# A change to a kernel

A Trainium2 kernel in raw Bass. Each change is traced through the code before it is run; then its result is given, and at the end why.

## The inputs

From the reference program:

~~~python
D_MODEL = 1024
BATCH = 1
SEQ = 512
DEPTH = 2
N_A_LAYERS = DEPTH // 2
N_B_LAYERS = DEPTH - N_A_LAYERS
GDN_HEADS = 8
GDN_DK = 128
GDN_DV = 128
D_QK = GDN_HEADS * GDN_DK
D_VA = GDN_HEADS * GDN_DV
GDN_CONV_CH = 2 * D_QK + D_VA
GDN_IN = 2 * D_QK + 2 * D_VA + 2 * GDN_HEADS
CONV_WIDTH = 4
CHUNK = 64
MLA_HEADS = 8
Q_LORA = 512
KV_LORA = 256
D_NOPE = 128
D_ROPE = 64
D_V = 128
ROPE_THETA = 10000.0
Q_BLOCK = 128
N_EXPERTS = 64
TOP_K = 8
N_GROUPS = 8
TOPK_GROUPS = 4
D_EXPERT = 256
D_SHARED = 256
ROUTED_SCALE = 2.5
EXPERT_BLOCK = 128
DN_ALPHA = (2 * DEPTH) ** 0.25
DN_BETA = (8 * DEPTH) ** -0.25
EPS = 1e-6
LN_EPS = 1e-5
F32 = jnp.float32
kernel_name = 'yoco_gdn_mla_moe_deepnorm'
~~~

The reference program's inputs, by name, type and shape:

~~~text
x: float32 [1, 512, 1024]
a_w_in: float32 [1, 1024, 4112]
a_conv_w: float32 [1, 4, 3072]
a_A_log: float32 [1, 8]
a_dt_bias: float32 [1, 8]
a_onorm_w: float32 [1, 128]
a_w_out: float32 [1, 1024, 1024]
b_w_dq: float32 [1, 1024, 512]
b_qnorm_w: float32 [1, 512]
b_w_uq: float32 [1, 512, 1536]
b_w_o: float32 [1, 1024, 1024]
kv_w_dkv: float32 [1024, 320]
kv_norm_w: float32 [256]
kv_w_ukv: float32 [256, 2048]
ln1_g: float32 [2, 1024]
ln1_b: float32 [2, 1024]
ln2_g: float32 [2, 1024]
ln2_b: float32 [2, 1024]
moe_w_router: float32 [2, 1024, 64]
moe_router_bias: float32 [2, 64]
moe_w_gate: float32 [2, 64, 1024, 256]
moe_w_up: float32 [2, 64, 1024, 256]
moe_w_down: float32 [2, 64, 256, 1024]
moe_ws_gate: float32 [2, 1024, 256]
moe_ws_up: float32 [2, 1024, 256]
moe_ws_down: float32 [2, 256, 1024]
~~~

## The kernel

This version passes the check below. Parts that the changes do not touch are left out, as marked.

~~~python
from contextlib import ExitStack
import numpy as np
import concourse.bass as bass
from concourse import mybir
F32 = mybir.dt.float32
F32R = mybir.dt.float32r
U32 = mybir.dt.uint32
I32 = mybir.dt.int32
ALU = mybir.AluOpType
ACT = mybir.ActivationFunctionType
AX = mybir.AxisListType
P = 128
T = 512
TT = T // P
D = 1024
KD = D // P
H = 8
HG = 4
CONV = 4
N_QKV = 3 * H
# ... lines 21 to 28 left out
GROUPS = 8
# ... lines 30 to 33 left out
SLOTS_IN_RING = 12
# ... lines 35 to 37 left out
UNIT = 2048
# ... lines 39 to 43 left out
CH_GU = 4
# ... lines 45 to 47 left out
EPS = 1e-6
LN_EPS = 1e-5
NEG = -3.0e38
SUB = 32
QUADS = P // SUB
# ... lines 53 to 73 left out
        self.sem, self.base = sem, 0
def build(nc, a, out):
    ctx = ExitStack()
    with ctx:
# ... lines 78 to 85 left out
        bank = [ctx.enter_context(nc.psum_tensor(f"bank{i}", [P, 512], F32)) for i in range(8)]
# ... lines 87 to 90 left out
        ring, ring_r = sb_both("ring", [P, SLOTS_IN_RING, UNIT])
# ... lines 92 to 94 left out
        ident = const[:, C_ID, :]
# ... lines 96 to 99 left out
        def heads(ap):
            return ap.rearrange("p (h q) -> p h q", q=P)
# ... lines 102 to 115 left out
        qkv_ready = sem("qkv_ready")
        qkv_w_hi = sem("qkv_w_hi")
        qkv_w_lo = sem("qkv_w_lo")
# ... lines 119 to 138 left out
        def flat(w):
# ... lines 140 to 207 left out
        def loaded(n):
            slot, turn_no, _ = place[n]
            done = sum(1 for m in in_slot[slot][:turn_no] if not isinstance(m, tuple))
            return slot_loaded[slot].sem, LOADED * (done + 1)
# ... lines 212 to 217 left out
        def load_units(sp, lo, hi):
            for n in range(lo, hi):
                view, width, _, _ = units[n]
                if slot_free(n):
                    used, value = slot_free(n)
                    sp.wait_ge(used.sem, value)
# ... lines 224 to 247 left out
        def act_copy_transposed(act, tt):
            for half in range(2):
                n = 2 * tt + half
                act.wait_ge(tr_ready.sem, tr_ready.base + n + 1)
                nc.scalar.copy(hT[:, half * 4:half * 4 + 4, tt * P:(tt + 1) * P], heads(bank[n % 2][:, :])).then_inc(tr_copied.sem, 1)
# ... lines 253 to 262 left out
        def act_rows(act, tt):
            for half in range(2):
                n = 2 * tt + half
                act.wait_ge(hT_ready.sem, hT_ready.base + n + 1)
                nc.scalar.copy(hT[:, half * 4:half * 4 + 4, tt * P:(tt + 1) * P], heads(bank[6 + half][:, :])).then_inc(hT_copied.sem, 1)
# ... lines 268 to 289 left out
        def dve_layer_norm(v, tt, stats, gain, bias):
# ... lines 291 to 299 left out
            nc.vector.scalar_tensor_tensor(out=r, in0=r, scalar=s[:, 14:15], in1=bias[:, :], op0=ALU.mult, op1=ALU.add).then_inc(ln_done.sem, 1)
# ... lines 301 to 317 left out
        SYSTEMS = TT * H
        BLOCK = SUB * SYSTEMS
# ... lines 320 to 323 left out
        lower = ring[:, 9, 0:BLOCK].rearrange("p (i j) -> p i j", j=SUB)
        solved = ring[:, 9, BLOCK:2 * BLOCK].rearrange("p (i c) -> p i c", c=SUB)
        X_sys, Y_sys = ring[:, 8, 0:BLOCK], ring[:, 9, 0:BLOCK]
        X_packed = ring[:, 8, BLOCK:2 * BLOCK].rearrange("p (c m) -> p c m", m=SYSTEMS)
        Y_packed = ring[:, 9, BLOCK:2 * BLOCK].rearrange("p (i m) -> p i m", m=SYSTEMS)
        sdec = ring[:, 8, 0:H * P].rearrange("p (h q) -> p h q", q=P)
        o_sq8 = ring[:, 9, 0:H * P].rearrange("p (h q) -> p h q", q=P)
        def quad(b):
            return slice(SUB * b, SUB * b + SUB)
        proj = ExitStack()
        w_ab = sb("w_ab", [P, KD, 2 * H], scope=proj)
        conv_rows = sb("conv_rows", [CONV * N_QKV, P], scope=proj)
        conv_w = sb("conv_w", [P, CONV, N_QKV], scope=proj)
# ... lines 337 to 340 left out
        squares = conv_out
        hT_h = sb("hT_h", [P, KD, T], F32R, scope=proj)
        hT_l = sb("hT_l", [P, KD, T], F32R, scope=proj)
        qkv_h = sb("qkv_h", [P, 2, KD // 2, P], F32R, scope=proj)
        qkv_l = sb("qkv_l", [P, 2, KD // 2, P], F32R, scope=proj)
        gate_in = sb("gate_in", [P, TT, H], scope=proj)
        gate_abs = sb("gate_abs", [P, TT, H], scope=proj)
        one_row = sb("one_row", [P, 2 * H - 1 + P], scope=proj)
        sums = sb("sums", [P, T], scope=proj)
        sum_cols = sb("sum_cols", [P, TT, H], scope=proj)
        gcol_neg = sb("gcol_neg", [P, TT, H], scope=proj)
        sq_sys = sb("sq_sys", [P, SUB], scope=proj)
        gain_sys = sb("gain_sys", [P, SUB], scope=proj)
        beta_sys = sb("beta_sys", [P, SUB], scope=proj)
# ... lines 355 to 360 left out
        conv_done = sem("conv_done")
        hT_hi = sem("hT_hi")
        first_half_used = sem("first_half_used")
# ... lines 364 to 366 left out
        sums_ready = sem("sums_ready")
        sums_copied = sem("sums_copied")
        eps_set = sem("eps_set")
        v_copied = sem("v_copied")
        z_done = sem("z_done")
# ... lines 372 to 376 left out
        kq_done = sem("kq_done")
        packed_done = sem("packed_done")
# ... lines 379 to 381 left out
        z_used = sem("z_used")
        SMALL_0 = 16 * 4
        qkv_bank = (bank[4], bank[5], bank[0])
# ... lines 385 to 403 stand in the diff
            return ring[:, slot:slot + 2, k * 256:(k + 1) * 256]
        def z_parts(n):
            return [w[:, n % 2, :, :].rearrange("p a b -> p (a b)") for w in (qkv_h, qkv_l)]
# ... lines 407 to 413 stand in the diff
                unit_wait(act, 12 + 2 * half)
                unit_wait(act, 13 + 2 * half)
            if n < 2:
                used = qkv_ready if n else first_half_used
                act.wait_ge(used.sem, used.base + N_QKV)
            elif (n - 2) % KD == KD - 1:
                act.wait_ge(z_ready.sem, z_ready.base + TT * ((n - 2) // KD + 1))
            else:
                act.wait_ge(z_used.sem, z_used.base + (n - 2) // KD * (KD - 1) + (n - 2) % KD + 1)
            nc.scalar.copy(two_halves(z_parts(n)[0]), z_cols(n)).then_inc(qkv_w_hi.sem, 1)
# ... lines 424 to 429 stand in the diff
            v.wait_ge(qkv_w_hi.sem, qkv_w_hi.base + 2 * N_QKV + n + 1)
            high, low = z_parts(n)
            nc.vector.tensor_tensor(two_halves(low), z_cols(n), two_halves(high).bitcast(F32), ALU.subtract).then_inc(qkv_w_lo.sem, 1)
        def act_open_gate(act, half):
            for tt in range(TT):
                act.wait_ge(z_ready.sem, z_ready.base + TT * half + tt + 1)
                nc.scalar.activation(z_gate[:, tt, half * 512:(half + 1) * 512], z_bank(half, tt)[:, :], ACT.Silu).then_inc(z_done.sem, 1)
        with nc.Block(name="gdn_projections") as block:
# ... lines 438 to 445 left out
            def _(act):
# ... lines 447 to 450 left out
                for n in range(2 * TT):
# ... lines 452 to 454 left out
                    nc.scalar.copy(hT[:, k, tok], heads(bank[n % 2][:, :]))
                    nc.scalar.copy(hT_h[:, k, tok], heads(bank[n % 2][:, :])).then_inc(hT_hi.sem, 1)
                act_qkv_hi(act, 0, range(2))
# ... lines 458 to 466 left out
                def copy_v(h):
                    act.wait_ge(side_ready.sem, side_ready.base + h + 1)
                    nc.scalar.copy(v_tok[:, :, h, :], heads(bank[6 + h % 2][:, :])).then_inc(v_copied.sem, 1)
# ... lines 470 to 480 left out
                def distances(first):
                    if first == 0:
                        act.wait_ge(gate_rows_in.sem, gate_rows_in.base + 16)
                    tt, h0 = divmod(first, H)
                    for h in range(h0, h0 + 4):
                        last = nc.scalar.activation(sym[:, tt, h, :], sym[:, tt, h, :], ACT.Abs, bias=gcol_neg[:, tt, h:h + 1])
                    if first % 16 == 12:
# ... lines 488 to 496 stand in the diff
                    last.then_inc(packed_done.sem, 1)
                def square_pair(n):
                    for c in (2 * n, 2 * n + 1):
                        if c >= 2:
                            act.wait_ge(sums_ready.sem, sums_ready.base + c - 1)
                        else:
# ... lines 503 to 514 stand in the diff
                    dst = qkT[:, c, :] if c < 2 * H else conv_act[:, c % 2, :]
                    nc.scalar.activation(dst, conv_out[:, c % 2, :], ACT.Silu).then_inc(silu_done.sem, 1)
                    if c >= 2 * H + 2:
                        copy_v(c - 2 - 2 * H)
                    if c == 3:
                        gate_rows()
                    elif c == 4:
                        load_gate_rows()
                    elif 6 <= c < 14:
# ... lines 524 to 537 stand in the diff
                    if n == KD - 2:
                        act.wait_ge(norms_ready.sem, norms_ready.base + 1)
                        nc.scalar.activation(k_norm[:, :, :], k_norm[:, :, :], ACT.Sqrt).then_inc(k_root.sem, 1)
                    elif n == KD + 1:
                        act_open_gate(act, 0)
            @block.tensor
            def _(pe):
# ... lines 545 to 547 left out
                nc.tensor.transpose(bank[3][:, 0:CONV * N_QKV], conv_rows[:, :], const[0:CONV * N_QKV, C_ID, 0:CONV * N_QKV]).then_inc(convw_ready.sem, 1)
# ... lines 549 to 554 left out
                def transpose_v(h):
# ... lines 556 to 559 left out
                    for tt in range(TT):
                        last = nc.tensor.transpose(bank[6 + h % 2][:, tt * P:(tt + 1) * P], conv_act[:, c % 2, tt * P:(tt + 1) * P], ident)
# ... lines 562 to 570 left out
                def keys_queries(u):
                    tt, pair = divmod(u, KQ_PAIRS)
                    if u == 0:
                        pe.wait_ge(silu_done.sem, silu_done.base + 2 * H)
                    if u >= 3:
                        pe.wait_ge(kq_done.sem, kq_done.base + u - 2)
                    for j in range(2):
                        h, tok = 2 * pair + j, slice(tt * P, (tt + 1) * P)
                        last = nc.tensor.matmul(kq_bank(u)[:, 2 * j * P:2 * (j + 1) * P], lhsT=qkT[:, H + h, tok], rhs=qk_of[:, :, h, tok], start=True, stop=True)
                    last.then_inc(kq_ready.sem, 1)
                def sum_squares(c):
# ... lines 582 to 621 stand in the diff
                        wh, wl = z_parts(n)
                        nc.tensor.matmul(out, lhsT=hT_l[:, k, tok], rhs=wh, start=k == 0, stop=False)
                        nc.tensor.matmul(out, lhsT=hT_h[:, k, tok], rhs=wl, start=False, stop=False)
                        last = nc.tensor.matmul(out, lhsT=hT_h[:, k, tok], rhs=wh, start=False, stop=k == KD - 1)
                        if k == KD - 1:
                            last.then_inc(z_ready.sem, 1)
                        elif tt == TT - 1:
# ... lines 629 to 635 left out
                    elif n == KD + 6:
                        transpose_sums()
            @block.vector
            def _(v):
                for n in range(2 * TT):
# ... lines 641 to 643 left out
                    nc.vector.tensor_tensor(hT_l[:, k, tok], heads(bank[n % 2][:, :]), hT_h[:, k, tok].bitcast(F32), ALU.subtract).then_inc(tr_copied.sem, 1)
                dve_qkv_lo(v, 0, range(2))
                v.wait_ge(convw_ready.sem, convw_ready.base + 1)
                link(v, "dve", nc.vector.tensor_copy(conv_w[:, :, :], bank[3][:, 0:CONV * N_QKV].rearrange("p (j c) -> p j c", c=N_QKV)))
# ... lines 648 to 650 left out
                nc.vector.tensor_tensor(gate_in[:, :, :], ab[:, :, 0:H], dt_bias[:, :].unsqueeze(1).to_broadcast([P, TT, H]), ALU.add).then_inc(ab_dve.sem, 1)
                link(v, "dve", nc.vector.tensor_single_scalar(beta[:, :, :], beta[:, :, :], 1.0, ALU.add))
                link(v, "dve", nc.vector.reciprocal(beta[:, :, :], beta[:, :, :]))
                v.wait_ge(ab_act.sem, ab_act.base + 3)
                link(v, "dve", nc.vector.scalar_tensor_tensor(out=gate_in[:, :, :], in0=gate_in[:, :, :], scalar=0.0, in1=gate_abs[:, :, :], op0=ALU.max, op1=ALU.add))
                nc.vector.scalar_tensor_tensor(out=g_tok[:, :, :], in0=gate_in[:, :, :], scalar=-1.0, in1=a_log[:, :].unsqueeze(1).to_broadcast([P, TT, H]), op0=ALU.mult, op1=ALU.mult).then_inc(g_ready.sem, 1)
                nc.vector.transpose(beta_sys[:, :], beta[:, :, :].rearrange("p t h -> p (t h)"))
                own = lambda ins: link(v, "dve", ins)
                def decayed(u):
                    tt, pair = divmod(u, KQ_PAIRS)
                    if u % (2 * KQ_PAIRS) == 0:
                        v.wait_ge(sym_done.sem, sym_done.base + u // (2 * KQ_PAIRS) + 1)
                    v.wait_ge(kq_ready.sem, kq_ready.base + u + 1)
                    c0 = tt % 2 * H * P + pair * 2 * P
                    dst = ring[:, 4 + tt // 2:11 + tt // 2:6, c0:c0 + 2 * P].rearrange("p a (h q) -> p a h q", q=P)
# ... lines 666 to 702 stand in the diff
                    x, y = qkv_bank[c % 3], conv_out[:, c % 2, :]
                    link(v, "dve", nc.vector.tensor_scalar(y, x[:, :], conv_w[:, CONV - 1, c:c + 1], None, ALU.mult))
                    for back in range(1, CONV):
                        if back == CONV - 1 and c + 2 < N_QKV:
                            dve_qkv_lo(v, c + 2, [0])
                        w = conv_w[:, CONV - 1 - back, c:c + 1]
                        ins = nc.vector.scalar_tensor_tensor(out=y[:, back:T], in0=x[:, 0:T - back], scalar=w, in1=y[:, back:T], op0=ALU.mult, op1=ALU.add)
# ... lines 710 to 737 stand in the diff
                nc.gpsimd.memset(eps_col[:, 0:1], EPS).then_inc(eps_set.sem, 1)
                nc.gpsimd.memset(eps_col[:, 1:2], LN_EPS).then_inc(eps_set.sem, 1)
                nc.gpsimd.memset(one_row[:, :], 0.0).then_inc(eps_set.sem, 1)
                pool.wait_ge(eps_set.sem, eps_set.base + 3)
                nc.gpsimd.memset(one_row[:, 2 * H - 1:2 * H], 1.0).then_inc(eps_set.sem, 1)
                pool.wait_ge(qkv_w_lo.sem, qkv_w_lo.base + 2 * N_QKV)
                nc.gpsimd.memset(ring[:, 9, BLOCK:2 * BLOCK], 0.0).then_inc(z_identity.sem, 1)
                pool.wait_ge(z_identity.sem, z_identity.base + 1)
                nc.gpsimd.memset(ring[:, 9, BLOCK:2 * BLOCK:SUB + 1], 1.0).then_inc(z_identity.sem, 1)
# ... lines 747 to 763 left out
        def dve_rms(v, tt):
            o = v_tok[:, tt, :, :]
            link(v, "dve", nc.vector.tensor_tensor(o, o, o_rms[:, tt, :].unsqueeze(2).to_broadcast([P, H, P]), ALU.mult))
        def dve_gate(v, tt):
            o = v_tok[:, tt, :, :]
            if tt == 0:
                v.wait_ge(z_done.sem, z_done.base + 2 * TT)
            nc.vector.tensor_tensor(o, o, heads(z_gate[:, tt, :]), ALU.mult).then_inc(gated_ready.sem, 1)
# ... lines 772 to 777 left out
        def per_head(ap):
            return ap.unsqueeze(2).to_broadcast([P, HG, P])
        def own_blocks(b):
            return X0[quad(b), :, quad(b)], X_packed, Y0[quad(b), :, quad(b)], Y_packed
        with nc.Block(name="gdn_delta_rule") as block:
# ... lines 783 to 793 left out
            def _(pe):
                def keys_T(tt, g):
                    if tt > 0:
                        pe.wait_ge(state_done.sem, state_done.base + at(tt - 1, g))
                    for h in range(HG):
                        last = nc.tensor.transpose(banks_of(g)[0][:, h * P:(h + 1) * P], qkT[:, H + HG * g + h, tt * P:(tt + 1) * P], ident)
                    last.then_inc(ktok_ready.sem, 1)
# ... lines 801 to 807 left out
                def inverse5(tt, g):
                    pe.wait_ge(p5_copied.sem, p5_copied.base + at(tt, g))
                    pe.wait_ge(ym_done.sem, ym_done.base + tt + 1)
                    if tt == 0 and g == 0:
                        pe.wait_ge(z_done.sem, z_done.base + 2 * TT)
# ... lines 813 to 815 left out
                def transpose_X(tt, g):
                    pe.wait_ge(x_done.sem, x_done.base + at(tt, g))
                    for h in range(HG):
                        last = nc.tensor.transpose(banks_of(g)[1][:, h * P:(h + 1) * P], X[:, HG * g + h, :], ident)
# ... lines 820 to 858 left out
                    for h in range(HG if tt < TT - 1 else 0):
                        last = nc.tensor.matmul(banks_of(g)[0][:, h * P:(h + 1) * P], lhsT=k_dec[:, HG * g + h, :], rhs=v_new[:, HG * g + h, :], start=True, stop=True)
                    last.then_inc(scan_ready.sem, 1)
# ... lines 862 to 873 stand in the diff
                        if ahead:
                            inverse5(tt + 1, g)
                    for g in range(2) if ahead else ():
                        if tt >= 0:
                            keys_T(tt + 1, g)
# ... lines 879 to 885 left out
            def _(act):
                def systems_x(tt):
                    act.wait_ge(x_done.sem, x_done.base + 2 * tt)
                    for b in range(QUADS):
# ... lines 890 to 893 left out
                def systems_y(tt):
# ... lines 895 to 898 left out
                    for b in range(QUADS):
# ... lines 900 to 906 left out
                for tt in range(-1, TT):
# ... lines 908 to 910 left out
                    for g in range(2) if ahead else ():
                        act.wait_ge(p5_ready.sem, p5_ready.base + at(tt + 1, g))
                        nc.scalar.copy(prod[:, hs(g), :], heads(banks_of(g)[1][:, :])).then_inc(p5_copied.sem, 1)
                    for g in range(2) if tt >= 0 else ():
                        act.wait_ge(scan_ready.sem, scan_ready.base + at(tt, g))
                        nc.scalar.copy(v_tok[:, tt, hs(g), :], heads(banks_of(g)[3][:, :])).then_inc(o_copied.sem, 1)
                    if tt == 0:
                        nc.scalar.activation(q_gain[:, :, :], q_gain2[:, :, :], ACT.Sqrt, scale=float(P))
                    for g in range(2) if ahead else ():
                        act.wait_ge(t_ready.sem, t_ready.base + at(tt + 1, g))
                        nc.scalar.copy(Y[:, hs(g), :], heads(banks_of(g)[1][:, :])).then_inc(t_copied.sem, 1)
                        act.wait_ge(p6_ready.sem, p6_ready.base + at(tt + 1, g))
                        nc.scalar.copy(prod[:, hs(g), :], heads(banks_of(g)[2][:, :])).then_inc(p6_copied.sem, 1)
# ... lines 924 to 926 left out
                    for g in range(2) if ahead else ():
                        act.wait_ge(uw_ready.sem, uw_ready.base + at(tt + 1, g))
                        if tt >= 0:
                            nc.scalar.copy(keg_wT[:, hs(g), :], heads(banks_of(g)[2][:, :]))
                            nc.scalar.copy(v_tok[:, tt + 1, hs(g), :], heads(banks_of(g)[1][:, :])).then_inc(uw_copied.sem, 1)
                        else:
                            nc.scalar.copy(v_new[:, hs(g), :], heads(banks_of(g)[1][:, :])).then_inc(uw_copied.sem, 1)
            @block.vector
            def _(v):
# ... lines 936 to 943 left out
                def scale_keys(tt, g):
                    v.wait_ge(ktok_ready.sem, ktok_ready.base + at(tt, g))
                    ins = nc.vector.tensor_tensor(k_dec[:, hs(g), :], heads(banks_of(g)[0][:, :]), per_head(ecol[:, 1, tt, hs(g)]), ALU.mult)
                    if tt > 0:
                        ins = nc.vector.tensor_tensor(keg_wT[:, hs(g), :], heads(banks_of(g)[0][:, :]), per_head(ecol[:, 0, tt, hs(g)]), ALU.mult)
                    ins.then_inc(k_scaled.sem, 1)
                def new_values(tt, g):
                    v.wait_ge(ws_ready.sem, ws_ready.base + at(tt - 1, g))
                    nc.vector.tensor_tensor(v_new[:, hs(g), :], v_tok[:, tt, hs(g), :], heads(banks_of(g)[0][:, :]), ALU.subtract).then_inc(vnew_done.sem, 1)
                def new_state(tt, g):
                    v.wait_ge(scan_ready.sem, scan_ready.base + at(tt, g))
                    if tt > 0:
                        v.wait_ge(state_decayed.sem, state_decayed.base + at(tt - 1, g))
                        ins = nc.vector.tensor_tensor(state[:, hs(g), :], sdec[:, hs(g), :], heads(banks_of(g)[0][:, :]), ALU.add)
# ... lines 958 to 960 left out
                def new_X(tt, g):
                    v.wait_ge(i5_ready.sem, i5_ready.base + at(tt, g))
                    v.wait_ge(xm_done.sem, xm_done.base + tt + 1)
                    nc.vector.tensor_tensor(X[:, hs(g), :], X0[:, hs(g), :], heads(banks_of(g)[2][:, :]), ALU.subtract).then_inc(x_done.sem, 1)
                def new_Y(tt, g):
                    v.wait_ge(i6_ready.sem, i6_ready.base + at(tt, g))
                    nc.vector.tensor_tensor(Y[:, hs(g), :], Y[:, hs(g), :], heads(banks_of(g)[1][:, :]), ALU.subtract).then_inc(y_done64.sem, 1)
# ... lines 968 to 997 left out
            def _(pool):
# ... lines 999 to 1007 left out
                def decay_state(tt, g):
                    pool.wait_ge(state_done.sem, state_done.base + at(tt - 1, g))
                    nc.gpsimd.tensor_tensor(sdec[:, hs(g), :], state[:, hs(g), :], eg_rows[:, tt - 1, hs(g), P - 1:P].to_broadcast([P, HG, P]), ALU.mult).then_inc(state_decayed.sem, 1)
# ... lines 1011 to 1034 left out
        def mixer_out(name, layer, mix_h, mix_l, w_hi):
# ... lines 1036 to 1042 left out
            def w_cols(n):
                half, k = divmod(n, KD)
                slot = slot_of(u0 + 2 * half)
                return ring[:, slot:slot + 2, k * 256:(k + 1) * 256]
            def w_low(n):
                half, k = divmod(n, KD)
                slot = slot_of(u0 + 2 * half)
# ... lines 1050 to 1060 left out
            def w_lo(v, n):
                v.wait_ge(w_hi_done.sem, w_hi_done.base + n + 1)
                nc.vector.tensor_tensor(w_low(n), w_cols(n), w_high(n).rearrange("p (u c) -> p u c", u=2).bitcast(F32), ALU.subtract).then_inc(w_lo_done.sem, 1)
            with nc.Block(name=name) as block:
                @block.sync
                def _(sp):
                    sp.dma_start(gain[:, :], a["ln1_g"][layer].partition_broadcast(P)).then_inc(small_in.sem, 16)
                    sp.dma_start(bias[:, :], a["ln1_b"][layer].partition_broadcast(P)).then_inc(small_in.sem, 16)
                    sp.dma_start(w_router[layer][:, :], flat(a["moe_w_router"][layer])).then_inc(router_in.sem, 16)
# ... lines 1070 to 1102 left out
                def _(v):
# ... lines 1104 to 1108 left out
                    for tt in range(TT):
                        for half in range(2):
# ... lines 1111 to 1115 left out
                            nc.vector.scalar_tensor_tensor(out=r, in0=r, scalar=ALPHA, in1=bank[4 + n % 2][:, :], op0=ALU.mult, op1=ALU.add).then_inc(mixed_added.sem, 1)
# ... lines 1117 to 1160 left out
        small_in.base = SMALL_0
# ... lines 1162 to 1183 left out
        def act_gated_hi(act, tt):
            if tt == 0:
                act.wait_ge(onorm_in.sem, onorm_in.base + 16)
            for half in range(2):
                n = 2 * tt + half
                act.wait_ge(tr_ready.sem, tr_ready.base + n + 1)
                nc.scalar.activation(gated_h[:, half * 4:half * 4 + 4, tt * P:(tt + 1) * P], heads(bank[n % 2][:, :]), ACT.Copy, scale=onorm[:, 0:1]).then_inc(gated_hi.sem, 1)
        def dve_gated_lo(v, tt):
            for half in range(2):
# ... lines 1193 to 1195 left out
                nc.vector.scalar_tensor_tensor(out=gated_l[:, k, tok], in0=heads(bank[n % 2][:, :]), scalar=onorm[:, 0:1], in1=gated_h[:, k, tok].bitcast(F32), op0=ALU.mult, op1=ALU.subtract).then_inc(tr_copied.sem, 1)
# ... lines 1197 to 1202 left out
        def moe(layer):
# ... lines 1204 to 1289 left out
            def pe_gate_up(pe, r, i, shared=False, halfway=lambda: None):
# ... lines 1291 to 1301 left out
                for k in range(KD):
                    c, part = divmod(k, KD // CH_GU)
# ... lines 1304 to 1373 left out
            def act_rows_T(act, r, i):
                for half in range(2):
# ... lines 1376 to 1378 left out
                    nc.scalar.copy(xgT_h[:, r % 2, 4 * half:4 * half + 4, :], heads(bank[2 + half][:, :])).then_inc(xgT_hi.sem, 1)
# ... lines 1380 to 1387 left out
            def act_down_hi(act, r, i, shared=False):
# ... lines 1389 to 1392 left out
                nc.scalar.copy(down_h[:, :], ring[:, down_slot, 0:CH]).then_inc(down_hi.sem, 1)
# ... lines 1394 to 1406 left out
            def act_last_hm_T(act):
# ... lines 1408 to 1410 left out
                nc.scalar.copy(hmT_f[:, :, :], heads(bank[4][:, 0:2 * P])).then_inc(hmT_copied.sem, 1)
# ... lines 1412 to 1474 left out
            def dve_index(v, done):
                nc.vector.tensor_scalar(index_all[:, :], bank[5][:, T // 2:T // 2 + E], -1.0, float(T), ALU.mult, ALU.add).then_inc(done.sem, 1)
# ... lines 1477 to 1483 left out
            def dve_rows_T(v, r, i):
                for half in range(2):
                    v.wait_ge(xgT_hi.sem, xgT_hi.base + 2 * r + 1 + half + 8 * i)
                    k = slice(4 * half, 4 * half + 4)
                    nc.vector.tensor_tensor(xgT_l[:, r % 2, k, :], heads(bank[2 + half][:, :]), xgT_h[:, r % 2, k, :].bitcast(F32), ALU.subtract).then_inc(xgT_copied.sem, 1)
            def dve_hm_T(v, r, i, shared=False):
                m = r if shared else TT + r
                v.wait_ge(hmT_hi.sem, hmT_hi.base + m + 1 + 4 * i)
                nc.vector.tensor_tensor(hmT_l[:, m % 2, :], bank[4][:, 0:P], hmT_h[:, m % 2, :].bitcast(F32), ALU.subtract).then_inc(hmT_copied.sem, 1)
            def dve_gu_lo(v, r, i, parts):
                gate_slot, _, _ = item_units(r, i, False)
                for c in parts:
                    v.wait_ge(gu_hi.sem, gu_hi.base + CH_GU * r + c + 1 + 4 * CH_GU * i)
                    nc.vector.tensor_tensor(gu_l[:, c, :, :], gate_up_cols(gate_slot, c * CH // 2, CH // 2), gu_h[:, c, :, :].bitcast(F32), ALU.subtract).then_inc(gu_lo.sem, 1)
            def dve_down_lo(v, r, i, shared=False):
# ... lines 1499 to 1501 left out
                nc.vector.tensor_tensor(down_l[:, :], ring[:, down_slot, 0:CH], down_h[:, :].bitcast(F32), ALU.subtract).then_inc(down_lo.sem, 1)
            def dve_sum(v, tt):
# ... lines 1504 to 1506 left out
                for half in range(2):
                    c = slice(half * 512, half * 512 + 512)
                    ins = nc.vector.scalar_tensor_tensor(out=y[tt % 2][:, c], in0=resid[:, tt, c], scalar=ALPHA, in1=down_bank(tt, half)[:, :], op0=ALU.mult, op1=ALU.add)
# ... lines 1510 to 1529 left out
            def dve_route(v, while_tokens_turn):
# ... lines 1531 to 1550 left out
                own = group_score[:, :, :].unsqueeze(3).to_broadcast([P, TT, GROUPS, GROUPS])
                low = const[:, C_LOW, 0:GROUPS * GROUPS].unsqueeze(1).to_broadcast([P, TT, GROUPS * GROUPS])
# ... lines 1553 to 1571 left out
                tt_(token_at[:, :, :, :], picked[:, :, :].rearrange("p (h j) e -> p j h e", h=2), const[:, C_TOK, 0:TT].rearrange("p (h j) -> p j h", h=2).unsqueeze(3).to_broadcast([P, 2, 2, E]), ALU.mult).then_inc(token_done.sem, 1)
# ... lines 1573 to 1667 left out
            def dve_over(v):
                steps_done = [0]
                def own(ins):
                    steps_done[0] += 1
                    ins.then_inc(ov["own"].sem, 1)
                    v.wait_ge(ov["own"].sem, ov["own"].base + steps_done[0])
# ... lines 1674 to 1751 left out
            def act_sum_of(act, tt):
                s, spent = stats[:, tt, :], xg[tt % 2][:, 0:D]
# ... lines 1754 to 1757 left out
            def act_spread_of(act, tt):
                s, spent = stats[:, tt, :], xg[tt % 2][:, 0:D]
# ... lines 1760 to 1786 left out
            with nc.Block(name=f"moe{layer}") as block:
                @block.sync
                def _(sp):
# ... lines 1790 to 1795 left out
                    def load_unit(r, i, j):
                        n = U + 3 * r + j
                        if slot_free(n):
                            used, value = slot_free(n)
# ... lines 1800 to 1901 left out
                def _(v):
                    dve_route(v, lambda: dve_product(v, 0, 0, True))
                    own = lambda ins: link(v, "dve", ins)
# ... lines 1905 to 2340 left out
~~~

## The check

Each version is built for the chip and then run in the instruction-level simulator with its race detector on. The run must end, and the outputs must be finite and agree with the reference within bounds. A version can fail by a data race, a semaphore race, a deadlock, NaN or inf, wrong values, a read of memory that it has not written, or a refusal by the build. The simulator fills memory that was never written with NaN and refuses most reads of bytes that still belong to an earlier tile. The race detector takes semaphore waits and drains, with what follows from them, as order. Queue order serves between TensorE's matmuls and transposes, except in the row-tile case below; on another engine it does not order a compute instruction's write after an earlier compute instruction's read, whatever the distance. It also counts as data races, when nothing orders them, two engines on one PSUM bank and 32-partition quadrant, reads included; two matmuls from different row tiles of one tiling mode into one bank and quadrant; and two Pool instructions in which different Q7 cores both read or both write the same 16 partitions, the cores being counted from each operand's start partition. A wait on an engine's compute instruction covers its earlier compute instructions. Most reads of SBUF or PSUM bytes last written under another tensor's name are refused, padding included.

## Change 1, to the kernel above

~~~diff
--- before.py
+++ after.py
@@ -385,19 +385,24 @@
         def qkv_cols(c, part):
             u, half = divmod(c, 2)
             return unit_cols(u)[:, 4 * part:4 * part + 4, half * P:(half + 1) * P]
+        TWO_DEEP = 2 * H + 1
+        second_h, second_l = (ring_r[:, 10, BLOCK * j:BLOCK * j + BLOCK].rearrange("p (a k q) -> p a k q", a=2, q=P) for j in range(2))
+        def split_of(c):
+            return (second_h, second_l) if c < TWO_DEEP and c % 2 else (qkv_h[:, :, :, :], qkv_l[:, :, :, :])
         def act_qkv_hi(act, c, parts):
             for part in parts:
                 if c % 2 == 0 and part == 0:
                     unit_wait(act, c // 2)
-                if c >= 1 and part == 0:
-                    act.wait_ge(first_half_used.sem, first_half_used.base + c)
-                elif c >= 1:
-                    act.wait_ge(qkv_ready.sem, qkv_ready.base + c)
-                nc.scalar.copy(qkv_h[:, part, :, :], qkv_cols(c, part)).then_inc(qkv_w_hi.sem, 1)
+                used = c - 1 if c < TWO_DEEP else c
+                if used >= 1 and part == 0:
+                    act.wait_ge(first_half_used.sem, first_half_used.base + used)
+                elif used >= 1:
+                    act.wait_ge(qkv_ready.sem, qkv_ready.base + used)
+                nc.scalar.copy(split_of(c)[0][:, part, :, :], qkv_cols(c, part)).then_inc(qkv_w_hi.sem, 1)
         def dve_qkv_lo(v, c, parts):
             for part in parts:
                 v.wait_ge(qkv_w_hi.sem, qkv_w_hi.base + 2 * c + part + 1)
-                nc.vector.tensor_tensor(qkv_l[:, part, :, :], qkv_cols(c, part), qkv_h[:, part, :, :].bitcast(F32), ALU.subtract).then_inc(qkv_w_lo.sem, 1)
+                nc.vector.tensor_tensor(split_of(c)[1][:, part, :, :], qkv_cols(c, part), split_of(c)[0][:, part, :, :].bitcast(F32), ALU.subtract).then_inc(qkv_w_lo.sem, 1)
         def z_cols(n):
             half, k = divmod(n, KD)
             slot = slot_of(12 + 2 * half)
@@ -407,7 +412,7 @@
         def two_halves(ap):
             return ap.rearrange("p (u b) -> p u b", u=2)
         def z_bank(half, tt):
-            return bank[(4, 5, 0, 1, 3, 7, 2, 6)[TT * half + tt]]
+            return bank[(1, 2, 3, 5, 4, 0, 7, 6)[TT * half + tt]]
         def act_z_hi(act, n):
             half, k = divmod(n, KD)
             if k == 0:
@@ -424,6 +429,9 @@
         KQ_PAIRS = H // 2
         KQ_UNITS = TT * KQ_PAIRS
         qk_of = qkT[:, :, :].rearrange("p (a h) t -> p a h t", a=2)
+        def kq_units(c):
+            first = 3 * (c - 1 - 2 * H)
+            return range(min(first, KQ_UNITS), min(first + 3, KQ_UNITS))
         def kq_bank(u):
             return bank[1 + u % 3]
         def dve_z_lo(v, n):
@@ -488,9 +496,10 @@
                         link(act, "act", last)
                 def decays(half):
                     nc.scalar.activation(sym[:, 2 * half:2 * half + 2, :, :], sym[:, 2 * half:2 * half + 2, :, :], ACT.Exp, scale=-1.0).then_inc(sym_done.sem, 1)
-                def pack(half):
+                def pack(half, part):
                     act.wait_ge(kq_done.sem, kq_done.base + 2 * KQ_PAIRS * (half + 1))
-                    for b in range(QUADS):
+                    act.wait_ge(qkv_w_lo.sem, qkv_w_lo.base + 2 * (N_QKV - 2))
+                    for b in (2 * part, 2 * part + 1):
                         dst = packed[quad(b), :, 2 * H * half:2 * H * (half + 1)]
                         src = ring[quad(b), 10 + half, :].rearrange("p (m q) -> p q m", q=P)[:, quad(b), :]
                         last = nc.scalar.copy(dst, src)
@@ -503,12 +512,17 @@
                             act.wait_ge(silu_done.sem, silu_done.base + N_QKV - 1 + c)
                         nc.scalar.activation(squares[:, c % 2, :], qkT[:, c, :], ACT.Square).then_inc(squared.sem, 1)
                 act.wait_ge(eps_set.sem, eps_set.base + 2)
-                act_qkv_hi(act, 1, [0])
+                act_qkv_hi(act, 1, range(2))
                 for c in range(N_QKV):
-                    if c + 1 < N_QKV:
+                    if TWO_DEEP <= c + 1 < N_QKV:
                         act_qkv_hi(act, c + 1, [1])
                     if c + 2 < N_QKV:
-                        act_qkv_hi(act, c + 2, [0])
+                        act_qkv_hi(act, c + 2, range(2) if c + 2 < TWO_DEEP else [0])
+                    elif c + 2 == N_QKV:
+                        act_z_hi(act, 0)
+                    else:
+                        act_z_hi(act, 1)
+                        pack(1, 1)
                     act.wait_ge(conv_done.sem, conv_done.base + c + 1)
                     if c >= 2 * H + 2:
                         act.wait_ge(side_ready.sem, side_ready.base + c - 2 * H - 1)
@@ -524,14 +538,14 @@
                         distances(4 * (c - 6))
                         if c in (9, 13):
                             decays((c - 9) // 4)
+                    elif c in (N_QKV - 4, N_QKV - 3):
+                        pack(0, c - N_QKV + 4)
                     elif c == N_QKV - 2:
-                        pack(0)
-                act_z_hi(act, 0)
+                        pack(1, 0)
                 copy_v(H - 2)
-                act_z_hi(act, 1)
-                pack(1)
+                act_z_hi(act, 2)
                 copy_v(H - 1)
-                for n in range(2, 2 * KD):
+                for n in range(3, 2 * KD):
                     if n >= KD + 4:
                         square_pair(n - KD - 4)
                     act_z_hi(act, n)
@@ -582,40 +596,41 @@
                     pe.wait_ge(squared.sem, squared.base + c + 1)
                     if c == 0:
                         pe.wait_ge(z_done.sem, z_done.base + 1)
-                    nc.tensor.matmul(bank[4][:, :], lhsT=one_row[:, 2 * H - 1 - c:2 * H - 1 - c + P], rhs=squares[:, c % 2, :], start=c == 0, stop=c == H - 1).then_inc(sums_ready.sem, 1)
+                    nc.tensor.matmul(bank[1][:, :], lhsT=one_row[:, 2 * H - 1 - c:2 * H - 1 - c + P], rhs=squares[:, c % 2, :], start=c == 0, stop=c == H - 1).then_inc(sums_ready.sem, 1)
                 def transpose_sums():
                     pe.wait_ge(sums_copied.sem, sums_copied.base + 1)
                     for tt in range(TT):
-                        last = nc.tensor.transpose(bank[4][:, tt * P:(tt + 1) * P], sums[:, tt * P:(tt + 1) * P], ident)
+                        last = nc.tensor.transpose(bank[1][:, tt * P:(tt + 1) * P], sums[:, tt * P:(tt + 1) * P], ident)
                     last.then_inc(sums_ready.sem, 1)
                 for c in range(N_QKV):
                     if c >= 3:
                         pe.wait_ge(conv_done.sem, conv_done.base + c - 2)
                     out = qkv_bank[c % 3][:, :]
+                    high, low = split_of(c)
                     for part in range(2):
                         pe.wait_ge(qkv_w_lo.sem, qkv_w_lo.base + 2 * c + part + 1)
                         for j in range(4):
                             k = 4 * part + j
-                            nc.tensor.matmul(out, lhsT=qkv_l[:, part, j, :], rhs=hT_h[:, k, :], start=k == 0, stop=False)
-                            nc.tensor.matmul(out, lhsT=qkv_h[:, part, j, :], rhs=hT_l[:, k, :], start=False, stop=False)
-                            last = nc.tensor.matmul(out, lhsT=qkv_h[:, part, j, :], rhs=hT_h[:, k, :], start=False, stop=k == KD - 1)
+                            nc.tensor.matmul(out, lhsT=low[:, part, j, :], rhs=hT_h[:, k, :], start=k == 0, stop=False)
+                            nc.tensor.matmul(out, lhsT=high[:, part, j, :], rhs=hT_l[:, k, :], start=False, stop=False)
+                            last = nc.tensor.matmul(out, lhsT=high[:, part, j, :], rhs=hT_h[:, k, :], start=False, stop=k == KD - 1)
                         last.then_inc(qkv_ready.sem if part else first_half_used.sem, 1)
                     if c == 2:
                         gate_sums()
                     if c > 2 * H:
                         transpose_v(c - 1 - 2 * H)
-                        keys_queries(2 * (c - 1 - 2 * H))
-                        keys_queries(2 * (c - 1 - 2 * H) + 1)
-                for u in range(2 * H - 2, KQ_UNITS):
-                    keys_queries(u)
+                        for u in kq_units(c):
+                            keys_queries(u)
                 for n in range(2 * KD):
                     half, k = divmod(n, KD)
                     pe.wait_ge(qkv_w_lo.sem, qkv_w_lo.base + 2 * N_QKV + n + 1)
                     for tt in range(TT):
                         if k == 0 and half == 0 and tt == 0:
+                            pe.wait_ge(kq_done.sem, kq_done.base + KQ_UNITS)
+                        elif k == 0 and tt == TT - 1 and half == 0:
+                            pe.wait_ge(conv_done.sem, conv_done.base + N_QKV - 1)
+                        elif k == 0 and tt == 1 and half == 1:
                             pe.wait_ge(conv_done.sem, conv_done.base + N_QKV)
-                        elif k == 0 and half == 0 and tt == TT - 1:
-                            pe.wait_ge(kq_done.sem, kq_done.base + KQ_UNITS)
                         elif k == 0 and half == 1 and tt == 0:
                             pe.wait_ge(v_copied.sem, v_copied.base + H)
                         out, tok = z_bank(half, tt)[:, :], slice(tt * P, (tt + 1) * P)
@@ -666,37 +681,38 @@
                     src = kq_bank(u)[:, :].rearrange("p (h a q) -> p a h q", a=2, q=P)
                     by = sym[:, tt, 2 * pair:2 * pair + 2, :].unsqueeze(1).to_broadcast([P, 2, 2, P])
                     nc.vector.tensor_tensor(dst, src, by, ALU.mult).then_inc(kq_done.sem, 1)
-                def systems():
-                    v.wait_ge(packed_done.sem, packed_done.base + 2)
+                def systems(between):
+                    v.wait_ge(packed_done.sem, packed_done.base + 4)
                     own(nc.vector.transpose(ring[:, 9, 0:BLOCK], ring[:, 8, 0:BLOCK]))
                     own(nc.vector.tensor_single_scalar(sq_sys[:, :], ring[:, 9, 0:BLOCK:SUB + 1], EPS, ALU.add))
                     nc.vector.transpose(k_norm[:, :, :].rearrange("p t h -> p (t h)"), sq_sys[:, :]).then_inc(norms_ready.sem, 1)
                     own(nc.vector.reciprocal(gain_sys[:, :], sq_sys[:, :]))
                     own(nc.vector.tensor_tensor(gain_sys[:, :], gain_sys[:, :], beta_sys[:, :], ALU.mult))
+                    between()
                     own(nc.vector.tensor_tensor(lower, lower, gain_sys[:, :].unsqueeze(2).to_broadcast([P, SUB, SUB]), ALU.mult))
                 def eliminate(j):
                     rows, cols = SUB - 1 - j, j + 1
                     part = outer[:, 0:rows * cols].rearrange("p (i c) -> p i c", c=cols)
                     own(nc.vector.tensor_tensor(part, lower[:, j + 1:, j:j + 1].to_broadcast([P, rows, cols]), solved[:, j:j + 1, 0:cols].to_broadcast([P, rows, cols]), ALU.mult))
                     own(nc.vector.tensor_tensor(solved[:, j + 1:, 0:cols], solved[:, j + 1:, 0:cols], part, ALU.subtract))
-                def inverses():
-                    by = gain_sys[:, :].unsqueeze(1).to_broadcast([P, SUB, SUB])
-                    own(nc.vector.tensor_tensor(X_sys.rearrange("p (c i) -> p i c", i=SUB), solved, by, ALU.mult))
-                    own(nc.vector.tensor_tensor(Y_sys.rearrange("p (i c) -> p i c", c=SUB), solved, by, ALU.mult))
-                    nc.vector.transpose(ring[:, 8, BLOCK:2 * BLOCK], X_sys)
-                    nc.vector.transpose(ring[:, 9, BLOCK:2 * BLOCK], Y_sys)
+                def inverse(scaled, flat, slot):
+                    own(nc.vector.tensor_tensor(scaled, solved, gain_sys[:, :].unsqueeze(1).to_broadcast([P, SUB, SUB]), ALU.mult))
+                    nc.vector.transpose(ring[:, slot, BLOCK:2 * BLOCK], flat)
                 def copy_sums():
                     v.wait_ge(sums_ready.sem, sums_ready.base + H)
-                    nc.vector.tensor_copy(sums[:, :], bank[4][:, :]).then_inc(sums_copied.sem, 1)
+                    nc.vector.tensor_copy(sums[:, :], bank[1][:, :]).then_inc(sums_copied.sem, 1)
                 def norms():
                     v.wait_ge(sums_ready.sem, sums_ready.base + H + 1)
-                    own(nc.vector.tensor_scalar(sum_cols[:, :, :], heads(bank[4][:, :])[:, :, 0:H], 1.0, EPS, ALU.mult, ALU.add))
+                    own(nc.vector.tensor_scalar(sum_cols[:, :, :], heads(bank[1][:, :])[:, :, 0:H], 1.0, EPS, ALU.mult, ALU.add))
                     own(nc.vector.reciprocal(q_gain2[:, :, :], sum_cols[:, :, :]))
                     nc.vector.tensor_single_scalar(q_gain2[:, :, :], q_gain2[:, :, :], 1.0 / (P * P), ALU.mult)
-                dve_qkv_lo(v, 1, [0])
+                dve_qkv_lo(v, 1, range(2))
                 for c in range(N_QKV):
-                    if c + 1 < N_QKV:
+                    if TWO_DEEP <= c + 1 < N_QKV:
                         dve_qkv_lo(v, c + 1, [1])
+                    elif c + 1 == N_QKV:
+                        dve_z_lo(v, 0)
+                        dve_z_lo(v, 1)
                     v.wait_ge(qkv_ready.sem, qkv_ready.base + c + 1)
                     if c >= 2:
                         v.wait_ge(silu_done.sem, silu_done.base + c - 1)
@@ -710,28 +726,29 @@
                         if back < CONV - 1:
                             link(v, "dve", ins)
                     ins.then_inc(conv_done.sem, 1)
+                    if c + 2 < TWO_DEEP:
+                        dve_qkv_lo(v, c + 2, [1])
                     if c > 2 * H:
-                        decayed(2 * (c - 1 - 2 * H))
-                        decayed(2 * (c - 1 - 2 * H) + 1)
-                dve_z_lo(v, 0)
-                for u in range(2 * H - 2, KQ_UNITS):
-                    decayed(u)
-                dve_z_lo(v, 1)
+                        for u in kq_units(c):
+                            decayed(u)
+                dve_z_lo(v, 2)
                 v.wait_ge(z_identity.sem, z_identity.base + 2)
-                systems()
-                low, spent = 2, 1.8
+                systems(lambda: dve_z_lo(v, 3))
+                low, spent = 4, 0.0
                 for j in range(SUB - 1):
-                    while low < KD + 6 and spent >= 1.8:
+                    room = 2.0 if low < KD + 2 else 3.9
+                    if spent >= room:
                         dve_z_lo(v, low)
-                        low, spent = low + 1, spent - 1.8
+                        low, spent = low + 1, spent - room
                     eliminate(j)
                     spent += 0.4 + 0.00208 * (SUB - 1 - j) * (j + 1)
-                for n in range(low, KD + 6):
+                inverse(X_sys.rearrange("p (c i) -> p i c", i=SUB), X_sys, 8)
+                dve_z_lo(v, low)
+                inverse(Y_sys.rearrange("p (i c) -> p i c", c=SUB), Y_sys, 9)
+                for n in range(low + 1, 2 * KD):
                     dve_z_lo(v, n)
-                copy_sums()
-                dve_z_lo(v, KD + 6)
-                dve_z_lo(v, KD + 7)
-                inverses()
+                    if n == KD + 6:
+                        copy_sums()
                 norms()
             @block.gpsimd
             def _(pool):
@@ -862,12 +879,13 @@
                 for tt in range(-1, TT):
                     ahead = tt + 1 < TT
                     for g in range(2):
-                        if tt < 0:
-                            keys_T(0, g)
-                        elif tt > 0:
+                        if tt > 0:
                             from_state(tt, g)
                         if ahead:
                             product5(tt + 1, g)
+                    for g in range(2) if tt < 0 else ():
+                        pe.wait_ge(z_done.sem, z_done.base + 2 * TT - 2)
+                        keys_T(0, g)
                     for g in range(2):
                         if tt >= 0:
                             from_values(tt, g)
~~~

### Trace

1. Hunks in order.
 - Split buffers: `second_h`, `second_l` are the two halves of ring slot 10 through `ring_r`, used for odd c below `TWO_DEEP` = 17. Touches `qkv_w_hi`, `qkv_w_lo`, `first_half_used`, `qkv_ready`.
 - `z_bank`: half 0 on banks 1, 2, 3, 5; half 1 on 4, 0, 7, 6.
 - `kq_units(c)`: three units per c from 17.
 - `pack(half, part)`: two quadrants a call, one more wait, four `packed_done`.
 - Act loop: hi splits of c + 2 moved ahead, `act_z_hi(0..2)` moved ahead.
 - PE: sums in bank 1, split operands, new bank waits.
 - DVE: `systems(between)`, `inverse` twice, z splits moved, `copy_sums` after split 14.
 - Delta rule: first `keys_T` moved behind `product5`, with a wait on `z_done`.

2. Hi buffers, first trips. Is a buffer rewritten while PE reads it? hi(1) writes slot 10 with `used` = 0, no earlier split in it. hi(2): `used` = 1, part 0 waits `first_half_used` 1, part 1 `qkv_ready` 1, so c=0 has released `qkv_h`. hi(3) waits 2, and c=1 was the last split in slot 10. hi(16) waits 15; its buffer was last used by c=14. hi(17) goes to `qkv_h`, last used by c=16, and waits 17. hi(18) waits 18. All match.

3. Counter order. Act issues (0), (1), then at loop c both parts of c+2 up to c=14 (giving 16). c=15 gives (17,0); c=16 gives (17,1),(18,0); c=22 gives (23,1). DVE issues (c+2,0) inside the convolution and (c+2,1) after it while c+2 < 17. c=14 gives (16,0),(16,1), c=15 gives (17,0), c=16 starts with (17,1). Both sequences are monotonic, so `2 * c + part + 1` names the right part. The low write waits for hi, and hi has waited for PE, which covers the old low readers.

4. Cycle at c=15/16? DVE in convolution 15 wants hi(17,0), which waits `first_half_used` 17, PE c=16 part 0. That needs lo(16,0), issued in convolution 14, and `conv_done` 14. No cycle.

5. Slot 10 against weights. Placement lines are left out. In the passing code `decayed(0)` writes slots 4 and 10 at c=17 and `decayed(8)` slots 5 and 11 at c=21, before unit 11 (c=22, 23) is fully split. So slots 10 and 11 do not hold units 10 and 11. Whether an early unit or a start-up tile sits in slot 10 at c=1..16 is not printed; this remains a risk, with no printed line showing a conflict.

6. Slot 10 handover. `decayed(0)` waits `kq_ready` 1; that PE instruction follows the c=15 matmuls, last readers of slot 10, and PE had waited on lo(15), hence hi(15). DVE's own earlier read is ordered through that same chain. Decayed units 0..7 fill the whole of slot 10 under `ring` before `pack(0, ...)` reads it. Producers write F32R, as for `qkv_h`, and the matmuls read the name that wrote.

7. kq units. c=17: 0,1,2; c=21: 12,13,14; c=22: 15; c=23: none. Sixteen in all on both engines. Unit 3 at PE c=18 waits `kq_done` 1, which DVE gives after convolution 17, needing `qkv_ready` 18, already issued. Unit 15 waits 13, given in DVE's c=21. `sym_done` 1 and 2 come from Act at c=9 and 13. No cycle.

8. `pack`. pack(0,0) at c=20 waits `kq_done` 8 (DVE c=19) and `qkv_w_lo` 44, which is lo(21,1), at the start of DVE c=20. Its hi was issued at the start of Act c=20. pack(1,0) at c=22 waits `kq_done` 16, given by DVE c=22 after convolution 22, which needs nothing later from Act than silu 21 and hi(23,1), already issued. pack(1,1) follows at c=23. Four increments meet `packed_done.base + 4`.

9. Early z splits. `act_z_hi(0)` at c=22 waits `first_half_used` 24: PE c=23 part 0 needs lo(23,0) (DVE convolution 21) and `conv_done` 21; PE's c=22 tail wants silu 21, already issued. `act_z_hi(1)` at c=23 waits `qkv_ready` 24, needing lo(23,1), at the start of DVE c=22. DVE at c=23 waits for both z hi copies; Act reaches them without convolution 23. `act_z_hi(2)` waits for PE z trip 0: `kq_done` 16 and `conv_done` 23, neither held by Act. The transposition of v head 7 is in left-out lines. Previously `copy_v(H - 1)` preceded `act_z_hi(2)`, so it must come before PE trip 2; moving z_hi(2) forward needs only PE trip 0. Closed.

10. Banks. kq uses 1, 2, 3; z half 0 tt=0 waits `kq_done` 16 for all three. tt=3 uses bank 5, last read by convolution 22 (22 % 3 = 1), and waits `conv_done` 23. Half 1: bank 4 was read by convolution 21; bank 0 by 23, waiting 24; banks 7 and 6 follow `v_copied` 8. Sums go to bank 1, z half 0 tt=0, whose gate read is `z_done` 1: exactly the wait at `c == 0`. `copy_sums` and `norms` read bank 1, with `sums_copied` between `copy_sums` and the transposes.

11. `copy_sums` after split 14: cycle? PE calls `transpose_sums` at trip 14, which itself needs lo 14. DVE gives lo 14, then copies after `sums_ready` 8. The previous order required those eight sums before lo 14, so they do not depend on it. Split 15 waits for hi 15, behind square pair 3, whose sums are also among the eight. Closed.

12. `systems` and `inverse`. `between` only inserts a z split; `lower` and `gain_sys` are completed by `own`. The X product is owned, then transposed into slot 8's second half. The Y product overwrites `lower`, whose eliminations are all owned. The Y transpose overwrites `solved` only after both products reading it are owned. In the elimination loop `low` rises by at most one per column. Summing 31 steps: 0.4·31 + 0.00208·5456 ≈ 23.7 of work. That allows about six splits at 2.0 (4..9) and two or three at 3.9, so `low` ends near 13 at most; `range(low + 1, 16)` still contains 14 and `copy_sums` runs. No split is skipped or doubled.

13. Delta rule. `new_X` reads `banks_of(g)[2]` and `scale_keys` reads `[0]`; the definition is left out. The fitting reading is banks 0..3 and 4..7. Then `keys_T(0, g)` writes 0 and 4, z half 1 tt=1 and tt=0, and `z_done` 6 covers both gate reads. `product5` writes 1 and 5, both read in the projections block. `inverse5` keeps its wait for 8. PE now runs `product5` before `keys_T`. DVE's order around `scale_keys(0, g)` is left out; if `product5` needed a DVE result behind it, PE would stall, but nothing printed shows that.

14. Weighing. Printed counts, banks and buffers close, and no fault is met. The riskiest new access is the hi/lo pair in slot 10, closed at its end by `v.wait_ge(kq_ready.sem, kq_ready.base + u + 1)` and between turns by `used = c - 1`. The remaining risk lies in slot placement and the delta-rule order, both unprinted. The forecast is a pass.

Verdict before the run: it passes the check (chance of passing: 72 in 100).

### Result

The version passed the check. It also gave the right result on a Trainium2 chip.

## Why change 1 passed

A near version deadlocked:

~~~text
DeadlockException: Deadlock detected!
simulate(): machine quiescent with 43 timeline(s) still parked — deadlock:
  core 0 I-1484: parked on SemWait { wait: SyncWait { sync_type: semaphore, id: 156, ant_name: Some("sums_copied"), wait_mode: sem_ge_imm, wait_value: Some(1), wait_reg: None }, receive_overhead_ns: 29 }
  core 0 I-2051: parked on SemWait { wait: SyncWait { sync_type: semaphore, id: 114, ant_name: Some("qkv_w_hi"), wait_mode: sem_ge_imm, wait_value: Some(65), wait_reg: None }, receive_ove
~~~

From that version to this one (the hunks that bear on the fault; 10 others are left out):

~~~diff
--- before.py
+++ after.py
@@ -728,13 +732,13 @@
                         for u in kq_units(c):
                             decayed(u)
-                dve_z_lo(v, 1)
                 dve_z_lo(v, 2)
                 v.wait_ge(z_identity.sem, z_identity.base + 2)
-                systems()
-                low, spent = 3, 1.8
+                systems(lambda: dve_z_lo(v, 3))
+                low, spent = 4, 0.0
                 for j in range(SUB - 1):
-                    if spent >= 1.8:
+                    room = 2.0 if low < KD + 2 else 3.9
+                    if spent >= room:
                         dve_z_lo(v, low)
-                        low, spent = low + 1, spent - 1.8
+                        low, spent = low + 1, spent - room
                     eliminate(j)
                     spent += 0.4 + 0.00208 * (SUB - 1 - j) * (j + 1)
~~~

The weakest place is the elimination loop on the Vector engine. Change 1 drops the old bound `low < KD + 6`, so only the budget keeps `low` within the z splits 0 to 15. Here `low, spent = 4, 0.0` and `room = 2.0 if low < KD + 2 else 3.9` do that. The loop's work totals 31 × 0.4 + 0.00208 × 5456 = 23.75, of which 23.28 is counted before the last column's test. Six splits at 2.0 and two at 3.9 leave `low` at 12. Then `dve_z_lo(v, low)` is split 12, and `range(low + 1, 2 * KD)` runs 13 to 15, reaching `if n == KD + 6:` and `copy_sums()`.

The near version has `low, spent = 3, 1.8` and charges 1.8 each time: 25.08 / 1.8 gives 13 splits, so `low` ends at 16. Its tail is not printed, since ten hunks are left out, but the message fits a tail that runs `dve_z_lo(v, low)` as here. `dve_z_lo(v, 16)` waits for 48 + 16 + 1 = 65 on `qkv_w_hi`, the value in the message. Act makes only 48 + 16 = 64 increments. With the tail as here, `copy_sums` lies behind that wait, and `range(17, 16)` would skip it anyway, so `transpose_sums` parks on `sums_copied` 1. The message names no engines, but in the printed code only the Vector engine's splits wait on `qkv_w_hi`, and only `transpose_sums` waits on `sums_copied`, so I-2051 is this Vector wait and I-1484 the TensorE wait.

The trace in hindsight. The forecast was right. Step 12 decided it: it summed the work, bounded `low` and saw that `copy_sums` still runs. Its "two or three at 3.9" is loose: a third needs 12 + 11.7 = 23.7, but 23.28 is available, so exactly two fire and `low` ends at 12, within its bound of "near 13 at most". It did not say that the removed `low < KD + 6` left the budget as the only bound. The other recounted values hold: kq units, waits 44, 16 and 24, banks, `z_done` 6.

Steps 5 and 13 rested on left-out lines (slot placement, `banks_of`, Vector order around `scale_keys`), as did the place of v head 7's transposition in step 9. The pass settles these doubts for the simulator; on the chip the result was right as well.

To carry over. When a cost budget decides how many pieces of work go inside a loop and its explicit bound is removed, sum the budget, compute the final index, and check that the tail neither waits for a piece that does not exist nor skips a step tied to one index.
